# A change to a kernel

A Trainium2 kernel in raw Bass. Each change is traced through the code before it is run; then its result is given, and at the end why.

## The inputs

From the reference program:

~~~python
D_MODEL = 1024
BATCH = 1
SEQ = 256
DEPTH = 2
NORM_EPS = 1e-6
D_FF = 256 * ((8 * D_MODEL // 3 + 255) // 256)
CHUNK = 64
MIX_W = D_MODEL
M_DH = 64
M_W = MIX_W // 4
M_HEADS = M_W // M_DH
R_DH = 64
R_W = MIX_W // 4
R_HEADS = R_W // R_DH
ROPE_BASE = 10000.0
G_DH = 128
G_W = MIX_W - M_W - R_W
G_HEADS = G_W // G_DH
CONV_K = 4
IN_SIZES = (M_W, M_W, M_W, M_W, M_HEADS, M_HEADS,
            R_W, R_W, R_W, R_W,
            G_W, G_W, G_W, G_W, G_HEADS, G_HEADS)
IN_W = sum(IN_SIZES)
D_MIX = D_MODEL
GLA_HEADS = 4
GLA_WIDTH = D_MIX // 2
GLA_DV = GLA_WIDTH // GLA_HEADS
GLA_DK = GLA_DV // 2
GLA_GATE_RANK = 16
GLA_GATE_NORMALIZER = 16.0
SGU_WIDTH = D_MIX - GLA_WIDTH
SGU_GROUPS = 4
SGU_GROUP_DIM = SGU_WIDTH // SGU_GROUPS
SGU_WINDOW = 128
COL_Q = GLA_HEADS * GLA_DK
COL_K = GLA_HEADS * GLA_DK
COL_V = GLA_WIDTH
COL_R = GLA_WIDTH
COL_A = GLA_GATE_RANK
COL_SU = SGU_WIDTH
COL_SV = SGU_WIDTH
PEER_HEADS = 8
PEER_NKEYS = 128
PEER_TOPK = 16
PEER_DQ = 256
def setup_inputs(seed=0):
    out = dict(first_inputs(seed))
    for name, value in second_inputs(seed + 1).items():
        if name != "x":
            out[name + "_2"] = value
    return out
def setup_inputs(seed=0):
    import zlib
    import numpy as np
    out = dict(_drawn_inputs(seed))
    spreads = {}
    factors = {'m_i_bias': 64.0,
     'm_out_norm': 4.452,
     'r_out_norm': 4.469,
     'g_out_norm': 3.413,
     'ffn2_norm': 3.595,
     'b_gate_2': 4.482,
     'gla_norm_g_2': 7.229,
     'sgu_ln_g_2': 7.656,
     'sgu_ln_b_2': 18.335,
     'sgu_b_2': 17.37}
    for name, (base, spread) in spreads.items():
        noise = np.random.default_rng([zlib.crc32(name.encode()), seed]).standard_normal(out[name].shape)
        drawn = base * np.exp(spread * noise) if base else spread * noise
        out[name] = __import__('jax').numpy.asarray(drawn.astype(out[name].dtype))
    for name, factor in factors.items():
        out[name] = (out[name] * factor).astype(out[name].dtype)
    return out
~~~

## The kernel

This version passes the check below. Parts that the changes do not touch are left out, as marked.

~~~python
from contextlib import ExitStack
import numpy as np
import concourse.bass as bass
from concourse import mybir
# ... lines 5 to 11 stand in the diff
P = 128
D = 1024
T = 256
NB = T // P
DC = D // P
DEPTH = 2
# ... lines 18 to 20 left out
RING = 3
SPLIT = 3
NKEYS = 128
TOPK = 16
PH = 8
HK = PH * TOPK
EPS1 = 1e-6
EPS2 = 1e-5
ALPHA = (2.0 * DEPTH) ** 0.25
# ... lines 30 to 40 stand in the diff
P_FFN1, P_MIX, P_FFN2, P_Y, P_CONV = 0, 8, 16, 24, 32
P_BIAS = P_CONV + 48
P_ALOG = P_BIAS + 12
# ... lines 44 to 50 stand in the diff
               ("ttm0", 2, 2), ("bb", 2, 0), ("ttm1", 2, 2), ("tok", 0, 16), ("inv0", 2, 0), ("qsum", 1, 0), ("turn0", 2, 0),
               ("mul1", 2, 0), ("add1", 2, 0), ("bM", 2, 0), ("turn1", 2, 0),
# ... lines 53 to 58 left out
               ("yT1", 4, 0), ("wout1", 0, 4)]
# ... lines 60 to 66 stand in the diff
def plan():
# ... lines 68 to 80 left out
BASE, UNITS = plan()
def build_program(nc, x, stream, consts, consts1, levels, p1, p2, swt, wa, wgu, rows1, rows2, rows3, out):
    ctx = ExitStack()
    with ctx:
        def sem(name):
            return ctx.enter_context(nc.semaphore(name))
        def at(name, place, shape, dt=F32):
            t = nc.alloc_sbuf_tensor_at(name, shape, dt, offset=SBUF_BASE + place)
            return t[tuple(slice(0, n) for n in shape)]
        arena = at("arena", 0, [P, NKEYS * T])
        ysp = at("ysp", 0, [P, 2, 4, T], F32R)
        scratch = at("scratch", 0, [P, NKEYS * T])
        place = 4 * NKEYS * T
        ring = at("ring", place, [P, RING, 1024])
# ... lines 95 to 99 left out
        back23 = at("back23", place, [P, 2, T])
        place += 16384
# ... lines 102 to 123 stand in the diff
        st = at("st", place, [P, 32])
        moments = st[:, 24:28].rearrange("p (b s) -> p b s", b=NB)
        gmx = at("gmx", place + 128, [P, PH])
# ... lines 127 to 129 left out
        back0 = at("back0", place + 1248, [P, T])
        back = (back0, back1, back23[:, 0, :], back23[:, 1, :])
        assert SBUF_BASE + place + 1248 + 1024 <= nc.sbuf_usable_end and SBUF_BASE >= nc.sbuf_base
        W = [ctx.enter_context(nc.psum_tensor(f"work{i}", [P, 512], F32)) for i in range(4)]
        ACC = [ctx.enter_context(nc.psum_tensor(f"acc{i}", [P, 512], F32)) for i in range(4)]
        ident = cst[:, C_ID:C_ID + 128]
# ... lines 136 to 200 left out
        def over(old, pattern, start=0, **sizes):
# ... lines 202 to 239 left out
        ssq2 = area(NB, 4)
# ... lines 241 to 251 stand in the diff
        tok_taken = sem("tok_taken")
        bank_free = [sem(f"bank_free{i}") for i in range(4)]
        acc_free = sem("acc_free")
        first_in = sem("first_in")
        const_in = sem("const_in")
        x_in = [sem(f"x_in{b}") for b in range(NB)]
        rows_in = sem("rows_in")
        side_in = sem("side_in")
        dve_step = sem("dve_step")
        act_step = sem("act_step")
        pool_step = sem("pool_step")
        stored = sem("stored")
# ... lines 264 to 270 stand in the diff
        g_moved = sem("g_moved")
        acts_out = sem("acts_out")
# ... lines 273 to 279 stand in the diff
        prod_done = sem("prod_done")
        act_high = sem("act_high")
        act_low = sem("act_low")
        xsp_high = sem("xsp_high")
        rows_free = sem("rows_free")
        side_free = sem("side_free")
        named = {}
        def ev(name):
            if name not in named:
                named[name] = sem(name)
            return named[name]
# ... lines 291 to 294 left out
        class Group:
            def __init__(self, part, name):
                self.k, self.j, self.u = BASE[part, name]
            def bank(self, q):
                return W[(self.k + q) % 4]
            def claim(self, pe, q, it=0):
                n = (self.k + q) // 4
                if n > 0:
                    pe.wait_ge(bank_free[(self.k + q) % 4], n + it)
            def ready(self, eng, q):
                eng.wait_ge(job_done, self.j + q + 1)
            def ready_unit(self, eng, i, it=0):
                eng.wait_ge(unit_done, self.u + i + 1 + it)
            def free(self, ins, q):
                ins.then_inc(bank_free[(self.k + q) % 4], 1)
            def freed(self, eng, q, it=0):
                eng.wait_ge(bank_free[(self.k + q) % 4], (self.k + q) // 4 + 1 + it)
# ... lines 312 to 315 left out
        class Pairs(Group):
            def bank(self, c):
                return W[(self.k + c // 2) % 4][:, T * (c % 2):T * (c % 2) + T]
            def both(self, c):
                return W[(self.k + c // 2) % 4][:, :]
            def free(self, ins, c, n=1):
                ins.then_inc(bank_free[(self.k + c // 2) % 4], n)
# ... lines 323 to 329 stand in the diff
            def __call__(self, ins):
                ins.then_inc(self.sem, 1)
                self.n += 1
                self.eng.wait_ge(self.sem, self.n)
        class Splitter:
            def __init__(self, eng, high):
                self.eng, self.high, self.next = eng, high, 0
            def one(self, n, it=0, body=6):
                src, dst = ring[:, n % RING, :], wsp[:, n % SPLIT, :, :]
                if self.high:
                    self.eng.wait_ge(slot_loaded[n % RING], 16 * (n // RING + 1) + (16 * body // RING) * it)
                    if n >= SPLIT:
                        self.eng.wait_ge(unit_done, n - SPLIT + 1 + body * it)
                    self.eng.activation(dst[:, 0, :], src, ACT.Copy).then_inc(high_done, 1)
                else:
                    self.eng.wait_ge(high_done, n + 1 + body * it)
                    self.eng.tensor_tensor(dst[:, 1, :], src, dst[:, 0, :].bitcast(F32), ALU.subtract)\
                        .then_inc(low_done, 1)
            def upto(self, n):
                while self.next <= min(n, UNITS - 1):
                    self.one(self.next)
                    self.next += 1
# ... lines 352 to 366 left out
        def _(sp):
            sp.dma_start(h[:, 0, :], x[0:P, :]).then_inc(x_in[0], 16)
            sp.dma_start(h[:, 1, :], x[P:T, :]).then_inc(x_in[1], 16)
            sp.dma_start(cst[:, :], consts).then_inc(first_in, 16)
            sp.dma_start(pr1[:, :, :], p1.rearrange("l p n -> p l n")).then_inc(first_in, 16)
            for n in range(RING):
                sp.dma_start(ring[:, n, :], stream[n]).then_inc(slot_loaded[n], 16)
            def load(n, it=0, body=0):
                sp.wait_ge(low_done, n - RING + 1 + body * it)
                sp.dma_start(ring[:, n % RING, :], stream[bass.ds(it * body + n, 1)].rearrange("a p n -> p (a n)"))\
                  .then_inc(slot_loaded[n % RING], 16)
            def loads(a, b):
                rounds = (b - a) // RING
                if rounds > 1:
                    with sp.Fori(0, rounds) as it:
                        for n in range(a, a + RING):
                            load(n, it, RING)
# ... lines 384 to 400 stand in the diff
                U, U2, V = (Group(f"peer{l}", name) for name in ("U", "U2", "V"))
                ahead = 2 * RING
                loads(at_unit, U.u + ahead)
                full = U_FIRST // UNITS_BODY
# ... lines 405 to 440 stand in the diff
                sp.dma_start(out[P * b:P * b + P, :], h[:, b, :]).then_inc(stored, 16)
            sp.wait_ge(stored, 16 * NB)
        served = [0]
        def serve(pool, a, times=1):
            for _ in range(times):
                served[0] += 1
                pool.wait_ge(ev("square_ready"), served[0])
                pool.tensor_tensor(a, a, mhalf.broadcast_to(a.shape), ALU.pow).then_inc(ev("rsqrt_ready"), 1)
        def pool_mix1(pool, step, part, l):
# ... lines 450 to 460 left out
                ins = pool.tensor_tensor(r4[m], qk[:, :, :, half, :], table, ALU.mult)
# ... lines 462 to 467 stand in the diff
            serve(pool, ssm)
# ... lines 469 to 472 left out
        def _(pool):
            def load_rows(a, b):
# ... lines 475 to 480 stand in the diff
                serve(pool, st[:, 2:3])
                serve(pool, st[:, 3:4])
                if l == 0:
                    pool.dma_start(masks, levels[LEVELS:2 * LEVELS].rearrange("n p t -> p n t")).then_inc(const_in, 16)
                    pool.dma_start(cst1, consts1).then_inc(const_in, 16)
                    pool.dma_start(pr2[:, :, :], p2.rearrange("l p n -> p l n")).then_inc(const_in, 16)
# ... lines 487 to 497 left out
            for l in range(DEPTH):
# ... lines 499 to 525 left out
                U = Group(f"peer{l}", "U")
                first = U.u + 3
                pool.wait_ge(low_done, first)
                with pool.Fori(0, POOL_LOWS // RING) as it:
                    for n in range(first, first + RING):
# ... lines 531 to 538 stand in the diff
        @block.tensor
        def _(pe):
            PARTS = ((0, 0), (0, 1), (1, 0))
            def busy_bank(G, q, n):
                G.claim(pe, q)
                for _ in range(n):
                    pe.matmul(G.bank(q)[:, :], lhsT=xsp[:, 0, 6, 0:128],
                              rhs=xcs[:, 4, :, :].rearrange("p s t -> p (s t)"), start=True, stop=True)
# ... lines 547 to 710 left out
                def spread(name, src, first, n):
                    G = Group(part, name)
                    for q in range(2):
                        G.claim(pe, q)
                        for i in range(2):
                            r = first + 2 * q + i
                            mm = pe.matmul(G.bank(q)[:, T * i:T * i + T],
                                           lhsT=ident[0:n, r:r + 1].to_broadcast([n, P]), rhs=src[0:n, :],
                                           start=True, stop=True)
                        mm.then_inc(job_done, 1)
# ... lines 721 to 1033 left out
            def peer(part, l):
# ... lines 1035 to 1042 left out
                for b in range(NB):
                    for i in range(PH):
# ... lines 1045 to 1053 left out
                        if b and i % 2:
                            mm.then_inc(job_done, 1)
                G = Group(part, "U")
                with pe.Fori(0, U_FIRST // UNITS_BODY) as it:
                    for q in range(UNITS_BODY):
                        G.claim(pe, q, it * (UNITS_BODY // 4))
                        product_unit(G, q, G.bank(q)[:, 0:T], it * UNITS_BODY)
                for q in range(U_FIRST // UNITS_BODY * UNITS_BODY, U_FIRST):
# ... lines 1062 to 1073 stand in the diff
                    U2.claim(pe, q - U_FIRST)
                    product_unit(U2, q - U_FIRST, U2.bank(q - U_FIRST)[:, 0:T])
                    for g in range(groups_behind(q - 1), groups_behind(q)):
                        n = GROUPS * l + g
                        pe.wait_ge(oh_ready, n + 1)
                        if g >= 4:
# ... lines 1080 to 1091 stand in the diff
                    pe.wait_ge(act_low, n * 6 + (TILES + NKEYS * l + i + 1))
                    down_unit(G, i, hsp[:, i % 2, :, :], first, last, 6 * n)
# ... lines 1094 to 1109 left out
        def _(act):
            step = Chain(act, act_step)
            split = Splitter(act, True)
            def xsp_highs(part, name, gain, first=0, n=DC, dst=xsp):
                G = Group(part, name)
                for q in range(n):
                    c = first + q
                    G.ready(act, q)
                    act.activation(dst[:, 0, c, :], G.bank(q)[:, 0:T], ACT.Copy,
                                   scale=1.0 if gain is None else gain[:, c:c + 1]).then_inc(xsp_high, 1)
# ... lines 1120 to 1166 left out
                def gate(t, it=0):
                    G.freed(act, 2 * t, it)
                    if tiles + t >= 2:
                        act.wait_ge(prod_done, tiles + t - 1 + 2 * it)
                    act.activation(sil[:, t % 2, :], gsum[:, t % 2, :], ACT.Silu).then_inc(silu_done, 1)
# ... lines 1172 to 1361 left out
            def mix2(part, l):
# ... lines 1363 to 1369 left out
                for q in range(4):
                    split.upto(G.u + q + 2)
                    G.ready_unit(act, q)
                    G.free(act.activation(qkT[:, (q + 2) % 4, :], G.bank(q)[:, 0:T], ACT.Copy,
                                          scale=0.125 if q < 2 else 1.0), q)
# ... lines 1375 to 1385 left out
                def taken(g):
                    func, at = ((ACT.Copy, 0), (ACT.Silu, 512), (ACT.Gelu, 1536), (ACT.Gelu, 1024))[g]
# ... lines 1388 to 1410 left out
            def peer(part, l):
# ... lines 1412 to 1420 left out
                for q in range(4):
# ... lines 1422 to 1468 stand in the diff
                    for j in range(2, 8):
                        stage(j, it)
                        split.one(G.u + j + 1, it)
# ... lines 1472 to 1488 left out
        def _(dve):
            step = Chain(dve, dve_step)
            ts, tt, stt = dve.tensor_scalar, dve.tensor_tensor, dve.scalar_tensor_tensor
# ... lines 1492 to 1906 left out
            def mix2(part, l):
# ... lines 1908 to 2013 left out
                dve.memset(st[:, 30:31], 0.0).then_inc(ev("y_ready"), 1)
                split.upto(K.u + 21)
# ... lines 2016 to 2025 stand in the diff
                split.upto(Group(part, "tt").u + 1)
                x_lows(part, None)
                U = Group(part, "U")
# ... lines 2029 to 2093 stand in the diff
                    n = GROUPS * l + g
                    if g >= OH_SLOTS:
                        dve.wait_ge(g_done, n - OH_SLOTS + 1)
                    slot = oh[:, g % OH_SLOTS]
                    for m in range(2):
                        ins = tt(slot[:, m], iota2.unsqueeze(1).broadcast_to([P, 2, NKEYS, 2]), spread(g, m), ALU.is_equal)
                    ins.then_inc(oh_equal, 1)
                def gate_parts(g):
# ... lines 2102 to 2112 stand in the diff
                        gate_parts(g)
                    split.upto(U.u + q + 1)
# ... lines 2115 to 2140 stand in the diff
                    for j in range(2, 14):
                        gate(j + 1, it)
                        low(j, it)
# ... lines 2144 to 2150 stand in the diff
                dve.wait_ge(h_back, 16 * (l + 1))
                dve.memset(st[:, 31:32], 0.0).then_inc(side_free, 1)
# ... lines 2153 to 2199 left out
def lay_out(v):
    units = np.empty((UNITS, P, 1024), np.float32)
    first = {n: u for n, (_, _, u) in BASE.items()}
# ... lines 2203 to 2216 left out
    p2 = np.zeros((DEPTH, P, Q_N), np.float32)
    wa = np.zeros((DEPTH, P, DC, 16), np.float32)
    for l in range(DEPTH):
# ... lines 2220 to 2224 left out
        for name, at, n in (("ttk", 0, 4), ("ttv", 4, 4), ("ttq0", 8, 2), ("ttq1", 10, 2), ("ttm0", 12, 2), ("ttm1", 14, 2)):
# ... lines 2226 to 2229 left out
        for at, name in ((P_FFN1, "ffn1_norm"), (P_MIX, "mix_norm"), (P_FFN2, "ffn2_norm")):
# ... lines 2231 to 2236 left out
        gates = np.concatenate([s[4], s[5], s[14], s[15]], 1)
# ... lines 2238 to 2251 left out
        p2[l, :, Q_GAIN + 4:Q_GAIN + 8] = 1.0
        p2[l, :, Q_BG:Q_BG + 2] = v["b_gate_2"][l].reshape(2, P).T
# ... lines 2254 to 2259 stand in the diff
    rows3 = np.stack([v["sgu_ln_g_2"], v["sgu_ln_b_2"]], 1)
# ... lines 2261 to 2276 left out
~~~

## The check

Each version is built for the chip and then run in the instruction-level simulator with its race detector on. The run must end, and the outputs must be finite and agree with the reference within bounds. A version can fail by a data race, a semaphore race, a deadlock, NaN or inf, wrong values, a read of memory that it has not written, or a refusal by the build. The simulator fills memory that was never written with NaN and refuses most reads of bytes that still belong to an earlier tile.

## Change 1, to the kernel above

~~~diff
--- before.py
+++ after.py
@@ -5,7 +5,7 @@
 F32 = mybir.dt.float32
 U32 = mybir.dt.uint32
 F32R = mybir.dt.float32r
-BF16 = mybir.dt.bfloat16
+F16 = mybir.dt.float16
 ALU = mybir.AluOpType
 ACT = mybir.ActivationFunctionType
 AX_X = mybir.AxisListType.X
@@ -30,11 +30,14 @@
 LOWEST = -3.0e38
 LEVELS = 7
 UNITS_BODY = 12
-U_FIRST = 62
-POOL_LOWS = 60
-SPILLED = 126
+U_FIRST = 92
+POOL_LOWS = 27
+EXP_AT = (31, 66)
+ZEROED = 16
 OH_SLOTS = 3
-GROUPS = T // 4
+GATE_SCALE = 2.0 ** 15
+GROUPS = P // 4
+ROUND = 16 * TOPK
 C_ID, C_TRI, C_ONE, C_IOTA = 0, 128, 256, 384
 C_N = C_IOTA + 128
 C_RET, C_COS, C_SIN, C_N1 = 0, 1024, 1088, 1152
@@ -44,7 +47,8 @@
 P_W16 = P_ALOG + 4
 P_N = P_W16 + 128
 Q_GAIN, Q_BG, Q_SB, Q_K1 = 0, 8, 10, 14
-Q_N = Q_K1 + 256
+Q_TOK = Q_K1 + 256
+Q_N = Q_TOK + 1
 FFN_STAGES = [("xT", 8, 0), ("ffn", 2 * FT, 3 * FT)]
 MIX1_STAGES = [("xT", 8, 0), ("small", 1, 0), ("gT", 1, 0), ("ttk", 4, 4), ("cums", 1, 0), ("ttv", 4, 4), ("rows", 1, 0), ("ksum", 1, 0),
                ("ttq0", 2, 2), ("bg", 2, 0), ("ttq1", 2, 2), ("mcols", 1, 0), ("brow", 1, 0), ("gkk", 2, 0),
@@ -60,7 +64,7 @@
 MIX2_STAGES = [("xT", 8, 0), ("small", 1, 0), ("logg", 1, 0), ("tt", 4, 4), ("tok", 0, 16), ("diag", 2, 0)]
 MIX2_STAGES += [(f"lvl{n}", 2, 0) for n in range(LEVELS + 1)]
 MIX2_STAGES += [("gla", 2, 0), ("yT0", 4, 0), ("sgu", 2, 0), ("yT1", 4, 0), ("wout", 0, 8)]
-PEER_STAGES = [("xT", 8, 0), ("tt", 16, 16), ("score", 4, 0), ("U", U_FIRST, U_FIRST), ("selT", 2, 0),
+PEER_STAGES = [("xT", 8, 0), ("tt", 16, 16), ("score", 4, 0), ("U", U_FIRST, U_FIRST), ("selT", 1, 0),
                ("U2", NKEYS - U_FIRST, NKEYS - U_FIRST), ("V", 0, NKEYS)]
 def groups_behind(q):
     return min(GROUPS, max(0, q - U_FIRST))
@@ -102,22 +106,23 @@
         h = at("h", place, [P, NB, D])
         sc1 = at("scores", place, [P, 2048])
         rows = at("rows_sb", place + 8192, [P, 2048])
-        oh = at("one_hots", place, [P, OH_SLOTS, 4, 2, NKEYS, 2], BF16)
-        selT = at("selT", place + 8192 + 4 * 1280, [P, 5, T], BF16)
-        hits = at("hits", place + 8192 + 4 * 768, [P, 2048], BF16)
-        topf2 = at("topf2", place + 8192 + 4 * 1792, [P, 2 * PH, TOPK, 2], BF16)
+        oh = at("one_hots", place, [P, OH_SLOTS, 3, 2, NKEYS, 2], F16)
+        selT = at("selT", place + 8192 + 4 * 1280, [P, 4, P], F16)
+        acts = at("acts", place + 8192 + 4 * 1536, [P, 4, P])
+        hits = at("hits", place + 8192 + 4 * 768, [P, 2048], F16)
+        topf2 = at("topf2", place + 8192 + 4 * 1792, [P, 2 * PH, TOPK, 2], F16)
         cst = at("cst", place + 16384, [P, C_N])
-        iota2 = at("iota2", place + 16384 + 4 * C_TRI, [P, NKEYS, 2], BF16)
+        iota2 = at("iota2", place + 16384 + 4 * C_TRI, [P, NKEYS, 2], F16)
         place += 16384 + 4 * C_N
         hsp = at("hsp", place, [P, 2, 2, T], F32R)
-        acts = at("acts", place, [P, 4, T])
+        spots = at("spots", place + 2048, [P, HK], U32)
         back1 = at("back1", place + 4096, [P, T])
         topv = at("topv", place, [P, 2 * PH, TOPK])
         topi = at("topi", place + 1024, [P, 2 * PH, TOPK], U32)
         posi = at("posi", place + 3072, [P, PH, TOPK], U32)
         posa = at("posa", place + 3584, [P, PH, TOPK], U32)
-        pfa = at("pfa", place + 4096, [P, PH, TOPK], BF16)
-        pfb = at("pfb", place + 4608, [P, PH, TOPK], BF16)
+        pfa = at("pfa", place + 4096, [P, PH, TOPK], F16)
+        pfb = at("pfb", place + 4608, [P, PH, TOPK], F16)
         place += 5120
         pr2 = at("pr2", place, [P, DEPTH, Q_N])
         place += -(-4 * DEPTH * Q_N // 32) * 32
@@ -241,11 +246,10 @@
         bst = area(NB, 6)
         bag = area(NB, 2)
         qT = arena[:, 0:16 * T].rearrange("p (a t) -> p a t", a=16)
-        gates = arena[:, :].rearrange("p (j t) -> p j t", j=NKEYS)
+        gates = arena[:, :].rearrange("p (j t) -> p j t", j=NKEYS)[:, :, P:T]
         selv = rows[:, 0:3 * 2 * HK].rearrange("p (b s k) -> p b s k", b=NB, s=3)
         cand = rows[:, 768:1792].rearrange("p (h n) -> p h n", h=PH // 2)
         cand2 = rows[:, 1792:2048]
-        rest = rows[:, 1920:2048]
         slot_loaded = [sem(f"slot_loaded{i}") for i in range(RING)]
         unit_done = sem("unit_done")
         job_done = sem("job_done")
@@ -264,7 +268,10 @@
         h_saved = sem("h_saved")
         h_back = sem("h_back")
         saved = nc.dram_tensor("h_saved_dram", (P, NB, D), F32, kind="Internal").ap()
-        acts_dram = nc.dram_tensor("acts_dram", (NKEYS, P, T), F32, kind="Internal").ap()
+        second_dram = [nc.dram_tensor(f"second_dram{l}", (NKEYS * P * T, 1), F32, kind="Internal").ap() for l in range(DEPTH)]
+        second_rows = [d.rearrange("(j p t) o -> j p (t o)", j=NKEYS, p=P) for d in second_dram]
+        zeroed = sem("zeroed")
+        scattered = sem("scattered")
         oh_equal = sem("oh_equal")
         oh_ready = sem("oh_ready")
         g_done = sem("g_done")
@@ -273,7 +280,6 @@
         acts_slot = [sem(f"acts_slot{i}") for i in range(4)]
         back_in = [sem(f"back_in{i}") for i in range(4)]
         gated = sem("gated")
-        gated_last = sem("gated_last")
         high_done = sem("high_done")
         low_done = sem("low_done")
         silu_done = sem("silu_done")
@@ -323,7 +329,7 @@
             def freed(self, eng, c):
                 eng.wait_ge(bank_free[(self.k + c // 2) % 4], (self.k + c // 2) // 4 + 1 + c % 2)
         def spills(slot):
-            return len([j for j in range(U_FIRST, SPILLED) if j % 4 == slot])
+            return len([j for j in range(U_FIRST, NKEYS) if j % 4 == slot])
         class Chain:
             def __init__(self, eng, semaphore):
                 self.eng, self.sem, self.n = eng, semaphore, 0
@@ -384,17 +390,17 @@
                     a += RING * rounds
                 for n in range(a, min(b, UNITS)):
                     load(n)
-            def act_out(U, j, q, it=0):
+            def act_out(U, l, j, q, it=0):
                 U.freed(sp, q, (UNITS_BODY // 4) * it)
                 if j < U_FIRST:
-                    sp.dma_start(acts_dram[bass.ds(it * UNITS_BODY + j, 1)].rearrange("a p t -> p (a t)"),
-                                 arena[:, bass.ds(it * (UNITS_BODY * T) + j * T, T)]).then_inc(acts_out, 16)
+                    sp.dma_start(second_rows[l][bass.ds(it * UNITS_BODY + j, 1)][:, :, P:T].rearrange("a p t -> p (a t)"),
+                                 arena[:, bass.ds(it * (UNITS_BODY * T) + j * T + P, P)]).then_inc(acts_out, 16)
                 else:
-                    sp.dma_start(acts_dram[j], acts[:, j % 4, :]).then_inc(acts_slot[j % 4], 16)
-            def act_back(l, j, it=0):
+                    sp.dma_start(second_rows[l][j][:, P:T], acts[:, j % 4, :]).then_inc(acts_slot[j % 4], 16)
+            def second_back(l, j, it=0):
                 if j >= 4:
-                    sp.wait_ge(gated, SPILLED * l + j - 3 + it * UNITS_BODY)
-                sp.dma_start(back[j % 4], acts_dram[bass.ds(it * UNITS_BODY + j, 1)].rearrange("a p t -> p (a t)"))\
+                    sp.wait_ge(gated, NKEYS * l + j - 3 + it * UNITS_BODY)
+                sp.dma_start(back[j % 4], second_rows[l][bass.ds(it * UNITS_BODY + j, 1)].rearrange("a p t -> p (a t)"))\
                   .then_inc(back_in[j % 4], 16)
             at_unit = RING
             for l in range(DEPTH):
@@ -405,36 +411,38 @@
                 with sp.Fori(0, full) as it:
                     for q in range(UNITS_BODY):
                         load(U.u + ahead + q, it, UNITS_BODY)
-                        act_out(U, q, q, it)
-                for q in range(full * UNITS_BODY, SPILLED):
+                        act_out(U, l, q, q, it)
+                for q in range(full * UNITS_BODY, NKEYS - 2):
                     load(U.u + ahead + q)
                     if q < U_FIRST:
-                        act_out(U, q, q)
+                        act_out(U, l, q, q)
                     else:
-                        act_out(U2, q, q - U_FIRST)
-                    if q == SPILLED - 1:
+                        act_out(U2, l, q, q - U_FIRST)
+                    if q == NKEYS - 6:
                         sp.wait_ge(acts_out, 16 * U_FIRST * (l + 1))
-                        sp.wait_ge(ev("sel_ready"), NB * (l + 1))
-                        act_back(l, 0)
-                        act_back(l, 1)
+                        sp.wait_ge(scattered, ROUND * PH * (l + 1))
+                        second_back(l, 0)
+                        second_back(l, 1)
+                for q in range(NKEYS - 2, NKEYS):
+                    act_out(U2, l, q, q - U_FIRST)
+                sp.wait_ge(unit_done, V.u)
+                second_back(l, 2)
+                second_back(l, 3)
+                load(U.u + ahead + NKEYS - 2)
+                load(U.u + ahead + NKEYS - 1)
                 for s in range(4):
                     sp.wait_ge(acts_slot[s], 16 * (l + 1) * spills(s))
-                sp.wait_ge(unit_done, V.u)
-                act_back(l, 2)
-                act_back(l, 3)
-                load(U.u + ahead + SPILLED)
-                load(U.u + ahead + SPILLED + 1)
                 for j in range(4, 7):
-                    act_back(l, j)
-                full = (SPILLED - 7) // UNITS_BODY
+                    second_back(l, j)
+                full = (NKEYS - 7) // UNITS_BODY
                 with sp.Fori(0, full) as it:
                     for q in range(UNITS_BODY):
                         load(V.u + ahead + q, it, UNITS_BODY)
-                        act_back(l, q + 7, it)
-                for q in range(full * UNITS_BODY, SPILLED - 7):
+                        second_back(l, q + 7, it)
+                for q in range(full * UNITS_BODY, NKEYS - 7):
                     load(V.u + ahead + q)
-                    act_back(l, q + 7)
-                at_unit = V.u + ahead + SPILLED - 7
+                    second_back(l, q + 7)
+                at_unit = V.u + ahead + NKEYS - 7
             loads(at_unit, UNITS)
             for b in range(NB):
                 sp.wait_ge(ev("out_ready"), b + 1)
@@ -462,6 +470,10 @@
             step(ins)
             pool.tensor_tensor(ro[:, :, :, 0, :], r4[0], r4[1], ALU.subtract)
             pool.tensor_tensor(ro[:, :, :, 1, :], r4[2], r4[3], ALU.add).then_inc(ev("rope_ready"), 1)
+            to_clear = second_dram[l].rearrange("(r k p t) o -> r p k (t o)", r=ZEROED, p=P, t=T)
+            for r in range(ZEROED):
+                pool.dma_start(to_clear[r][:, :, 0:P], back0[:, 0:P].unsqueeze(1).broadcast_to([P, NKEYS // ZEROED, P]))\
+                    .then_inc(zeroed, 16)
             pool.wait_ge(ev("conv_silu"), 3 * l + 3)
             pool.wait_ge(ev("egb_ready"), 4 * l + 4)
             pool.tensor_tensor(qe, cT[:, 0:4, 128:256], egb, ALU.mult).then_inc(ev("qe_ready"), 1)
@@ -475,6 +487,7 @@
                 pool.dma_start(rows[:, 0:a.shape[0]], a.partition_broadcast(P)).then_inc(rows_in, 16)
                 pool.dma_start(rows[:, 1024:1024 + b.shape[0]], b.partition_broadcast(P)).then_inc(rows_in, 16)
             step = Chain(pool, pool_step)
+            step(pool.memset(back0, 0.0))
             pool.memset(eps1, EPS1)
             step(pool.memset(mhalf, -0.5))
             for l in range(DEPTH):
@@ -531,8 +544,20 @@
                         pool.wait_ge(high_done, n + 1 + RING * it)
                         dst = wsp[:, n % SPLIT, :, :]
                         pool.tensor_tensor(dst[:, 1, :], ring[:, n % RING, :], dst[:, 0, :].bitcast(F32), ALU.subtract)                            .then_inc(low_done, 1)
+                pool.wait_ge(zeroed, 16 * ZEROED * (l + 1))
+                pool.wait_ge(ev("sel_ready"), NB * l + 1)
+                for i in range(PH):
+                    if PH * l + i:
+                        pool.wait_ge(scattered, ROUND * (PH * l + i))
+                    for n in range(TOPK * i, TOPK * i + TOPK):
+                        pool.indirect_dma_start(out=second_dram[l], in_=selv[:, 0, 2, n:n + 1], in_offset=None,
+                                                out_offset=bass.IndirectOffsetOnAxis(spots[:, n:n + 1], 0),
+                                                compute_op=ALU.add).then_inc(scattered, 16)
+                pool.wait_ge(scattered, ROUND * PH * (l + 1))
                 pool.wait_ge(g_done, GROUPS * (l + 1))
                 pool.dma_start(h, saved).then_inc(h_back, 16)
+                for s in range(4):
+                    pool.wait_ge(acts_slot[s], 16 * (l + 1) * spills(s))
                 load_rows(rows2[2 * l + 2, 0], rows2[2 * l + 2, 1])
                 serve(pool, moments[:, 0, 1:2])
                 serve(pool, moments[:, 1, 1:2])
@@ -1062,12 +1087,11 @@
                     G.claim(pe, q)
                     product_unit(G, q, G.bank(q)[:, 0:T])
                 G = Group(part, "selT")
-                for b in range(NB):
-                    G.claim(pe, b)
-                    pe.wait_ge(ev("sel_ready"), NB * (l + 1))
-                    for s in range(3):
-                        mm = pe.transpose(G.bank(b)[:, 128 * s:128 * s + 128], selv[:, b, s, :], ident)
-                    mm.then_inc(job_done, 1)
+                G.claim(pe, 0)
+                pe.wait_ge(ev("sel_ready"), NB * (l + 1))
+                for s in range(3):
+                    mm = pe.transpose(G.bank(0)[:, 128 * s:128 * s + 128], selv[:, 1, s, :], ident)
+                mm.then_inc(job_done, 1)
                 acc_claim(pe, part)
                 U2 = Group(part, "U2")
                 for q in range(U_FIRST, NKEYS):
@@ -1080,12 +1104,11 @@
                             pe.wait_ge(g_moved, n - 3)
                         slot = oh[:, g % OH_SLOTS]
                         for t in range(4):
-                            for m in (1, 2, 3):
+                            for m in (1, 2):
                                 mm = pe.matmul(ACC[g % 4][:, 128 * t:128 * t + 128], lhsT=slot[:, 0, t // 2, :, t % 2],
-                                               rhs=slot[:, m, t // 2, :, t % 2], start=(m == 1), stop=(m == 3))
+                                               rhs=slot[:, m, t // 2, :, t % 2], start=(m == 1), stop=(m == 2))
                         mm.then_inc(g_done, 1)
                 G = Group(part, "V")
-                busy_bank(G, 0, 11)
                 pe.wait_ge(g_moved, GROUPS * (l + 1))
                 def value_unit(i, first, last, it=None):
                     n = 0 if it is None else it
@@ -1422,47 +1445,50 @@
                     G.ready(act, q)
                     G.free(act.activation(sc1[:, 512 * q:512 * q + 512], G.bank(q)[:, :], ACT.Copy), q)
                 G, U2 = Group(part, "U"), Group(part, "U2")
-                with act.Fori(0, U_FIRST // UNITS_BODY) as it:
-                    for q in range(UNITS_BODY):
-                        split.one(G.u + q + 3, it, UNITS_BODY)
-                        G.ready_unit(act, q, it * UNITS_BODY)
-                        G.free(act.activation(arena[:, bass.ds(it * (UNITS_BODY * T) + q * T, T)],
-                                              G.bank(q)[:, 0:T], ACT.Gelu), q)
-                split.next = G.u + U_FIRST // UNITS_BODY * UNITS_BODY + 3
-                for b in range(NB):
+                def activate(q, it=0):
+                    split.one(G.u + q + 3, it, UNITS_BODY)
+                    G.ready_unit(act, q, it * UNITS_BODY)
+                    G.free(act.activation(arena[:, bass.ds(it * (UNITS_BODY * T) + q * T, T)], G.bank(q)[:, 0:T], ACT.Gelu), q)
+                def exponentials(b):
                     act.wait_ge(ev("smx_ready"), NB * l + b + 1)
                     act.activation(selv[:, b, 2, :], selv[:, b, 2, :], ACT.Exp).then_inc(ev("smx_exp"), 1)
-                for q in range(U_FIRST // UNITS_BODY * UNITS_BODY, U_FIRST):
-                    split.upto(G.u + q + 3)
-                    G.ready_unit(act, q)
-                    G.free(act.activation(arena[:, q * T:q * T + T], G.bank(q)[:, 0:T], ACT.Gelu), q)
+                def activate_all(first, last):
+                    rounds = (last - first) // UNITS_BODY
+                    with act.Fori(0, rounds) as it:
+                        for q in range(first, first + UNITS_BODY):
+                            activate(q, it)
+                    for q in range(first + rounds * UNITS_BODY, last):
+                        activate(q)
+                activate_all(0, EXP_AT[0])
+                exponentials(0)
+                activate_all(*EXP_AT)
+                exponentials(1)
+                activate_all(EXP_AT[1], U_FIRST)
+                split.next = G.u + U_FIRST + 3
                 V = Group(part, "V")
                 def stage(j, it=0):
-                    act.wait_ge(gated, it * 6 + (SPILLED * l + min(j, SPILLED - 1) + 1))
-                    if j == 0:
-                        for s in range(2):
-                            act.wait_ge(acts_slot[s], 16 * spills(s) * (l + 1))
-                    if j == 1:
-                        act.wait_ge(gated_last, (NKEYS - SPILLED) * (l + 1))
+                    act.wait_ge(gated, it * 6 + (NKEYS * l + j + 1))
                     if j >= 2:
                         V.ready_unit(act, j - 2, it * 6)
                     act.activation(hsp[:, j % 2, 0, :], arena[:, bass.ds(it * (6 * T) + j * T, T)], ACT.Copy)\
                        .then_inc(act_high, 1)
                 for q in range(U_FIRST, NKEYS):
                     i = q - U_FIRST
-                    if q == NKEYS - 1:
-                        stage(0)
                     split.upto(G.u + q + 3)
                     U2.ready_unit(act, i)
                     if i >= 4:
                         act.wait_ge(acts_slot[q % 4], 16 * (spills(q % 4) * l + i // 4))
-                    U2.free(act.activation(acts[:, q % 4, :], U2.bank(i)[:, 0:T], ACT.Gelu), i)
+                    act.activation(arena[:, q * T:q * T + P], U2.bank(i)[:, 0:P], ACT.Gelu)
+                    U2.free(act.activation(acts[:, q % 4, :], U2.bank(i)[:, P:T], ACT.Gelu), i)
+                    if q == NKEYS - 2:
+                        stage(0)
                     for g in range(groups_behind(q - 1), groups_behind(q)):
                         if g == 0:
                             act.wait_ge(acts_out, 16 * U_FIRST * (l + 1))
                         act.wait_ge(g_done, GROUPS * l + g + 1)
                         act.activation(gates[:, :, 4 * g:4 * g + 4],
-                                       ACC[g % 4][:, :].rearrange("p (t j) -> p j t", t=4), ACT.Copy).then_inc(g_moved, 1)
+                                       ACC[g % 4][:, :].rearrange("p (t j) -> p j t", t=4), ACT.Copy,
+                                       scale=1.0 / GATE_SCALE).then_inc(g_moved, 1)
                 stage(1)
                 G = V
                 with act.Fori(0, 20) as it:
@@ -2016,10 +2042,12 @@
                 xsp_lows(part, "yT1", yg[:, l, :], 4, 4)
                 split.upto(Group(part, "wout").u + DC)
                 layer_norm(3 * l + 2, part, (Group(part, "wout"), DC - 1))
-            def top16(vals, idx, src, tmp):
+            def top16(vals, idx, src, tmp, between=None):
                 step(dve.max(vals[:, 0:8], src))
                 step(dve.max_index(idx[:, 0:8], vals[:, 0:8], src))
                 step(dve.match_replace(tmp, vals[:, 0:8], src, LOWEST))
+                if between is not None:
+                    between()
                 step(dve.max(vals[:, 8:16], tmp))
                 step(dve.max_index(idx[:, 8:16], vals[:, 8:16], tmp))
             def peer(part, l):
@@ -2029,65 +2057,101 @@
                 split.upto(U.u + 2)
                 for q in range(4):
                     Group(part, "score").freed(dve, q)
-                for b in range(NB):
-                    for half in range(2):
-                        heads = range(PH // 2 * half, PH // 2 * (half + 1))
-                        for i in heads:
-                            for m in range(2):
-                                c = 128 * m
-                                src = ACC[i // 2][:, 256 * (i % 2) + c:256 * (i % 2) + c + 128] if b == 0 \
-                                    else sc1[:, 256 * i + c:256 * i + c + 128]
-                                top16(topv[:, 2 * i + m, :], topi[:, 2 * i + m, :], src, cand2[:, 0:128])
-                        pairs = topv[:, PH * half:PH * (half + 1), :].rearrange("p (h m) k -> p h m k", m=2)
-                        step(tt(cand.rearrange("p h (a c) -> p h a c", a=TOPK),
-                                pairs[:, :, 0, :].unsqueeze(3).broadcast_to([P, PH // 2, TOPK, TOPK]),
-                                pairs[:, :, 1, :].unsqueeze(2).broadcast_to([P, PH // 2, TOPK, TOPK]), ALU.add))
-                        for i in heads:
-                            top16(selv[:, b, 2, 16 * i:16 * i + 16], posi[:, i, :], cand[:, i % (PH // 2), :], cand2)
-                    if b == 0:
-                        dve.memset(st[:, 31:32], 0.0).then_inc(acc_free, 1)
+                def low_next(n=1):
+                    split.upto(split.next + n - 1)
+                def first_choice(b, i, m):
+                    c = 128 * m
+                    src = sc1[:, 256 * i + c:256 * i + c + 128] if b else \
+                        ACC[i // 2][:, 256 * (i % 2) + c:256 * (i % 2) + c + 128]
+                    top16(topv[:, 2 * i + m, :], topi[:, 2 * i + m, :], src, cand2[:, 0:128])
+                def pair_sums(half):
+                    pairs = topv[:, PH * half:PH * (half + 1), :].rearrange("p (h m) k -> p h m k", m=2)
+                    step(tt(cand.rearrange("p h (a c) -> p h a c", a=TOPK),
+                            pairs[:, :, 0, :].unsqueeze(3).broadcast_to([P, PH // 2, TOPK, TOPK]),
+                            pairs[:, :, 1, :].unsqueeze(2).broadcast_to([P, PH // 2, TOPK, TOPK]), ALU.add))
+                def second_choice(b, i, between=None):
+                    top16(selv[:, b, 2, 16 * i:16 * i + 16], posi[:, i, :], cand[:, i % (PH // 2), :], cand2, between)
+                def places():
                     step(dve.tensor_copy(topf2, topi.unsqueeze(3).broadcast_to([P, 2 * PH, TOPK, 2])))
                     step(ts(posa, posi, 4, None, ALU.logical_shift_right))
                     step(ts(posi, posi, 15, None, ALU.bitwise_and))
                     step(dve.tensor_copy(pfa, posa))
                     step(dve.tensor_copy(pfb, posi))
-                    for m, place in ((0, pfa), (1, pfb)):
-                        at_k = place.rearrange("p h (k r) -> p (h k) r", r=2).unsqueeze(2).broadcast_to([P, PH * TOPK // 2, TOPK, 2])
-                        step(tt(hits.rearrange("p (k c r) -> p k c r", c=TOPK, r=2), at_k,
-                                iota2[:, 0:TOPK, :].unsqueeze(1).broadcast_to([P, PH * TOPK // 2, TOPK, 2]), ALU.is_equal))
-                        h3 = hits.rearrange("p (h k c) -> p h k c", h=PH, k=TOPK // 2)
-                        step(tt(h3, h3, topf2.rearrange("p (h m) c r -> p h m (c r)", m=2)[:, :, m, :].unsqueeze(2)
-                                .broadcast_to([P, PH, TOPK // 2, 2 * TOPK]), ALU.mult))
-                        step(dve.tensor_reduce(selv[:, b, m, :].rearrange("p (k r) -> p k r", r=2),
-                                               hits.rearrange("p (k c r) -> p k r c", c=TOPK, r=2), AX_X, ALU.add))
-                    g3 = selv[:, b, 2, :].rearrange("p (h k) -> p h k", h=PH)
+                def look_up(b, m, between):
+                    at_k = (pfa, pfb)[m].rearrange("p h (k r) -> p (h k) r", r=2).unsqueeze(2)\
+                        .broadcast_to([P, PH * TOPK // 2, TOPK, 2])
+                    step(tt(hits.rearrange("p (k c r) -> p k c r", c=TOPK, r=2), at_k,
+                            iota2[:, 0:TOPK, :].unsqueeze(1).broadcast_to([P, PH * TOPK // 2, TOPK, 2]), ALU.is_equal))
+                    h3 = hits.rearrange("p (h k c) -> p h k c", h=PH, k=TOPK // 2)
+                    step(tt(h3, h3, topf2.rearrange("p (h m) c r -> p h m (c r)", m=2)[:, :, m, :].unsqueeze(2)
+                            .broadcast_to([P, PH, TOPK // 2, 2 * TOPK]), ALU.mult))
+                    between()
+                    step(dve.tensor_reduce(selv[:, b, m, :].rearrange("p (k r) -> p k r", r=2),
+                                           hits.rearrange("p (k c r) -> p k r c", c=TOPK, r=2), AX_X, ALU.add))
+                    between()
+                def by_head(b):
+                    return selv[:, b, 2, :].rearrange("p (h k) -> p h k", h=PH)
+                def less_the_first(b):
+                    g3 = by_head(b)
                     step(dve.tensor_copy(gmx[:, 0:PH], g3[:, :, 0:1].rearrange("p h k -> p (h k)")))
                     tt(g3, g3, gmx[:, 0:PH].unsqueeze(2).broadcast_to([P, PH, TOPK]), ALU.subtract)\
                         .then_inc(ev("smx_ready"), 1)
-                    dve.wait_ge(ev("smx_ready"), NB * l + b + 1)
-                for b in range(NB):
-                    g3 = selv[:, b, 2, :].rearrange("p (h k) -> p h k", h=PH)
+                def gates_of(b):
+                    g3 = by_head(b)
                     dve.wait_ge(ev("smx_exp"), NB * l + b + 1)
                     step(dve.tensor_reduce(gmx[:, 0:PH], g3, AX_X, ALU.add))
                     step(dve.reciprocal(gmx[:, 0:PH], gmx[:, 0:PH]))
                     tt(g3, g3, gmx[:, 0:PH].unsqueeze(2).broadcast_to([P, PH, TOPK]), ALU.mult)\
                         .then_inc(ev("sel_ready"), 1)
-                    dve.wait_ge(ev("sel_ready"), NB * l + b + 1)
+                for half in range(2):
+                    for i in range(PH // 2 * half, PH // 2 * (half + 1)):
+                        for m in range(2):
+                            first_choice(0, i, m)
+                    pair_sums(half)
+                    for i in range(PH // 2 * half, PH // 2 * (half + 1)):
+                        second_choice(0, i)
+                dve.memset(st[:, 31:32], 0.0).then_inc(acc_free, 1)
+                places()
+                for m in range(2):
+                    look_up(0, m, lambda: None)
+                less_the_first(0)
+                step(stt(selv[:, 0, 0, :], selv[:, 0, 1, :], 128.0, selv[:, 0, 0, :], ALU.mult, ALU.add))
+                step(ts(spots, selv[:, 0, 0, :], 256.0, pr2[:, l, Q_TOK:Q_TOK + 1], ALU.mult, ALU.add))
                 split.next = U.u + 3 + POOL_LOWS
                 dve.wait_ge(low_done, split.next)
+                for i in range(PH // 2):
+                    for m in range(2):
+                        low_next()
+                        first_choice(1, i, m)
+                    if i == 0:
+                        gates_of(0)
+                for half in range(2):
+                    low_next()
+                    pair_sums(half)
+                    for i in range(PH // 2 * half, PH // 2 * (half + 1)):
+                        low_next()
+                        second_choice(1, i, low_next if i % 2 else None)
+                    if half == 0:
+                        for i in range(PH // 2, PH):
+                            for m in range(2):
+                                low_next()
+                                first_choice(1, i, m)
+                low_next()
+                places()
+                for m in range(2):
+                    low_next()
+                    look_up(1, m, low_next)
+                less_the_first(1)
+                low_next(3)
+                gates_of(1)
                 split.upto(U.u + U_FIRST + 1)
                 S = Group(part, "selT")
-                for b in range(NB):
-                    t = slice(128 * b, 128 * b + 128)
-                    S.ready(dve, b)
-                    dve.tensor_copy(selT[:, 0:2, t], S.bank(b)[:, 0:256].rearrange("p (s t) -> p s t", s=2))
-                    g = S.bank(b)[:, 256:384]
-                    step(dve.tensor_copy(selT[:, 2, t], g))
-                    step(tt(rest, g, selT[:, 2, t], ALU.subtract))
-                    step(dve.tensor_copy(selT[:, 3, t], rest))
-                    step(tt(rest, rest, selT[:, 3, t], ALU.subtract))
-                    step(dve.tensor_copy(selT[:, 4, t], rest))
-                    S.free(dve.memset(st[:, 31:32], 0.0), b)
+                S.ready(dve, 0)
+                dve.tensor_copy(selT[:, 0:2, :], S.bank(0)[:, 0:256].rearrange("p (s t) -> p s t", s=2))
+                g = S.bank(0)[:, 256:384]
+                step(ts(selT[:, 2, :], g, GATE_SCALE, None, ALU.mult))
+                step(stt(selT[:, 3, :], g, GATE_SCALE, selT[:, 2, :], ALU.mult, ALU.subtract))
+                S.free(dve.memset(st[:, 31:32], 0.0), 0)
                 def spread(g, m):
                     return selT[:, m, 4 * g:4 * g + 4].rearrange("p (a t) -> p a t", a=2).unsqueeze(2)                        .broadcast_to([P, 2, NKEYS, 2])
                 def one_hot(g):
@@ -2102,11 +2166,11 @@
                     n = GROUPS * l + g
                     dve.wait_ge(oh_equal, n + 1)
                     slot = oh[:, g % OH_SLOTS]
-                    for m in (2, 3, 1):
-                        ins = tt(slot[:, m], slot[:, 1], spread(g, {1: 2, 2: 3, 3: 4}[m]), ALU.mult)
+                    for m in (2, 1):
+                        ins = tt(slot[:, m], slot[:, 1], spread(g, {2: 2, 1: 3}[m]), ALU.mult)
                     ins.then_inc(oh_ready, 1)
                 one_hot(0)
-                for q in range(U_FIRST + 1, NKEYS):
+                for q in range(U_FIRST + 1, NKEYS - 2):
                     for g in range(groups_behind(q - 1), groups_behind(q)):
                         if g + 1 < GROUPS:
                             one_hot(g + 1)
@@ -2115,26 +2179,23 @@
                 U2 = Group(part, "U2")
                 V = Group(part, "V")
                 def gate(j, it=0):
-                    dve.wait_ge(back_in[j % 4], 16 * len([i for i in range(SPILLED) if i % 4 == j % 4]) * l
-                                + 16 * (j // 4 + 1) + 48 * it)
+                    dve.wait_ge(back_in[j % 4], 16 * (NKEYS // 4) * l + 16 * (j // 4 + 1) + 48 * it)
                     a = arena[:, bass.ds(it * (12 * T) + j * T, T)]
                     tt(a, a, back[j % 4], ALU.mult).then_inc(gated, 1)
-                def gate_last(j):
-                    U2.freed(dve, j - U_FIRST)
-                    a = arena[:, j * T:j * T + T]
-                    tt(a, a, acts[:, j % 4, :], ALU.mult).then_inc(gated_last, 1)
                 def low(j, it=0):
                     dve.wait_ge(act_high, it * 12 + (TILES + NKEYS * l + j + 1))
                     tt(hsp[:, j % 2, 1, :], arena[:, bass.ds(it * (12 * T) + j * T, T)],
                        hsp[:, j % 2, 0, :].bitcast(F32), ALU.subtract).then_inc(act_low, 1)
                 dve.wait_ge(g_moved, GROUPS * (l + 1))
                 gate(0)
-                for j in range(SPILLED, NKEYS):
-                    gate_last(j)
+                split.upto(V.u - 1)
+                gate(1)
+                split.upto(V.u)
                 low(0)
-                gate(1)
                 split.upto(V.u + 1)
                 low(1)
+                for q in range(NKEYS - 4, NKEYS):
+                    U2.freed(dve, q - U_FIRST)
                 split.upto(V.u + 2)
                 gate(2)
                 with dve.Fori(0, 10) as it:
@@ -2144,7 +2205,7 @@
                         split.one(V.u + j + 1, it, 12)
                 split.next = V.u + 123
                 for j in range(122, 128):
-                    if j + 1 < SPILLED:
+                    if j + 1 < NKEYS:
                         gate(j + 1)
                     low(j)
                     split.upto(V.u + j + 1)
@@ -2254,6 +2315,7 @@
         p2[l, :, Q_SB:Q_SB + 4] = v["sgu_b_2"][l].T
         p2[l, :, Q_K1:Q_K1 + 128] = v["peer_k1_2"][l].T
         p2[l, :, Q_K1 + 128:Q_K1 + 256] = v["peer_k2_2"][l].T
+        p2[l, :, Q_TOK] = np.arange(P)
     swt = np.ascontiguousarray(v["sgu_w_2"].transpose(0, 3, 1, 2))
     rows2 = np.stack([np.stack([v["ln_in_g_2"], v["ln_in_b_2"]])] +
                      [np.stack([v[f"ln{n}_g_2"][l], v[f"ln{n}_b_2"][l]]) for l in range(DEPTH) for n in (1, 2)])
~~~

### Trace

1. Diff, in order.
- Bfloat16 becomes float16. `U_FIRST` becomes 92, `POOL_LOWS` 27, `GROUPS` 32; `selT` becomes a one-bank stage.
- `oh` has 3 planes, `selT` is [P,4,P], `acts` moves into the `rows` bytes, and `spots` is new.
- `gates` covers tokens 128..255 only. `second_dram[l]` replaces `acts_dram`. `zeroed` and `scattered` are new; `gated_last` goes.
- SP: half-row spills and 128 returns.
- Pool: clears from `back0`, 128 scatters per layer, and `acts_slot` waits.
- PE: one transpose bank, two matmuls per token, no `busy_bank`.
- ACT: `activate_all`, exponentials at 31 and 66, arena and `acts` writes.
- DVE: block 0 first, block 1 interleaved with lows, `spots`, scaled gates.
- Host: `Q_TOK`.

2. Does `oh` reach live bytes? It is 3*3*512*2 = 9216 B from `place`, so it covers `rows` columns 0..255, that is `selv[:,0,0]` and `selv[:,0,1]`. The scatter reads `selv[:,0,2,n]`, columns 256..383, starting at byte 8192+1024 = 9216. They touch but do not overlap, and `spots` was computed earlier.

3. `acts` is columns 1536..2047, over the tails of `hits` and `cand` and over all of `topf2` and `cand2`. ACT writes it after U2 unit 0, which PE issues behind `pe.wait_ge(ev("sel_ready"), NB * (l + 1))`; DVE has finished those reads by then. `selT` ends at column 1536. `load_rows` comes after all four `acts_slot` waits.

4. `spots` is bytes 2048..2559 of the `hsp` area, inside `hsp[:,1,0]`. `stage(1)` writes that after `gated` reaches 128l+2. `gate(1)` needs `back_in[1]`, and SP issues that return after `sp.wait_ge(scattered, ROUND * PH * (l + 1))`. Ordered. For `pr2`, 4*2*271 = 2168 rounds to 2176, as 2160 did.

5. Indices: the matmul puts selector 0 on the partition and selector 1 on j. `spots` is (s1*128+s0)*256+token, which matches `(j p t)`. The maximum is 4194303, exact in fp32. In one head the 16 experts of a token differ and tokens differ, so one round names no element twice. Heads are separated by the wait at 256 per round.

6. Product: the arena's first half holds activations and `back` holds scattered gates. The second half holds gates and `back` holds spilled activations. Gates times 2^15 stay at or below 32768 in float16; the residual plane is added and ACT divides by `GATE_SCALE`. `gate_parts` forms plane 2 before overwriting plane 1. Values are consistent.

7. Splitter progress: pool lows cover U.u+3..29. Before `gates_of(0)` DVE lows 30 and 31. ACT's last activation before `exponentials(0)`, q=30, makes high 33, needing low 30 and unit 30. Both exist. Before `less_the_first(1)` the `low_next` calls number 8+7+8+7+1+6 = 37, so lows reach 66. Activation 65 makes high 68 and needs low 65. Low 66 needs high 66, made at q=63. No cycle.

8. Tail: SP at q=122 issues returns 0 and 1. ACT finishes `g_moved` at q=124. DVE has lowered 126, runs `gate(0)`, then low 127. ACT at q=126 makes high 129 (load at SP q=123 needs low 126), then `stage(0)`. ACT q=127 needs load 130, which needs low 127, already met. Low 128 precedes `low(0)`, and high 128 comes from q=125. Return 6 needs `gate(2)`, whose return 2 was issued after `unit_done` V.u. It advances.

9. Steady part: `back_in` rises by 48 per 12 gates, and 128/4 = 32 returns per slot per layer. SP returns q+7 run to 127 over 121 trips, and loads end at V.u+126 with `at_unit` V.u+127. `spills` is 9 per slot. Counts agree.

10. Late arena halves: ACT writes first halves for q=125..127 after the last `g_moved`. DVE waits `U2.freed` for the last four units before `gate(2)`; the increments sit on the later ACT instruction of each pair. Removing `busy_bank` drops a claim and 11 matmuls, and PE still waits for `g_moved` before V.

11. Is the clear ordered with the scatter? `pool_mix1` clears `second_dram[l]` with 16 DMAs, each adding 16 to one `zeroed`. Pool has two separate `for l in range(DEPTH)` loops, the U group in the second. Clearing sits with the first model's mix, so both layers' 32 DMAs, total 512, appear to be issued before layer 0's scatter. The call lines themselves are left out.

12. The layer 0 wait is `pool.wait_ge(zeroed, 16 * ZEROED * (l + 1))`, that is 256 of 512. No printed line waits at 256 between the two sets of clears. The Trainium skill's DMA page says that DMAs in flight sharing a semaphore can fill each other's count, and that one queue does not order completion. So layer 1's increments can meet this wait while a layer 0 clear is unfinished.

13. Consequence on bytes: an unfinished layer 0 clear could erase a scattered gate. Also `second_back(0, 0)` overwrites `back0`, the source of layer 1's clears, with no full 512 wait before it. Does `back0` hold zero when layer 1 clears? Yes in issue order, as both clears precede any return. Actual timing puts them much earlier, so numbers would likely be right; only a detector that treats completions as unordered objects.

14. Scatter against SP spills: both write `second_dram[l]` concurrently, but columns 0..127 against 128..255, disjoint by element. That closes if accesses are tracked by address.

15. Weighing: allocation, values and progress close. What remains is the half-count wait on `zeroed`, met by increments of two layers' clears, with the `back0` overwrite as its data side. The semaphore form is met first. The forecast is a semaphore race, with real doubt because the DMAs lie far apart in time.

Verdict before the run: it fails with a semaphore race (chance of passing: 50 in 100).

### Result

The version passed the check. It also gave the right result on a Trainium2 chip.

## Why change 1 passed

A near version failed with a data race:

~~~text
RaceCondition: Single-core race (core 0)
WRITE(rows_sb_58) without proper synchronization with prior op READ(acts_61) that updates acts_slot2 to 128, but this WRITE only waited on acts_slot2 >= 96. Both are SDMA packets (numbered per (queue, engine) ring, over the whole run, in the order their producers registered them): prior is packets on HWDGE queue of SP (qSPDynamicHW) engines 0,1,2,3,4,5,6,7,8,9,10,11,12,13,14,15 (#643 on engine 0); current is packets on SWDGE queue 0 (qPoolDynamic) engines 0,1,2,3,4,5,6,7,8,9,10,11,12,13,14,15 (#177 on engine 0): different DMA queues, and nothing but a waited semaphore orders packets across que [cut]
[cut]
~~~

From that version to this one:

~~~diff
--- before.py
+++ after.py
@@ -557,4 +557,6 @@
                 pool.wait_ge(g_done, GROUPS * (l + 1))
                 pool.dma_start(h, saved).then_inc(h_back, 16)
+                for s in range(4):
+                    pool.wait_ge(acts_slot[s], 16 * (l + 1) * spills(s))
                 load_rows(rows2[2 * l + 2, 0], rows2[2 * l + 2, 1])
                 serve(pool, moments[:, 0, 1:2])
~~~

`acts` now sits at `place + 8192 + 4 * 1536`, which is columns 1536..2047 of `rows`. The second DMA of `load_rows` writes `rows` from column 1024 on and covers it. SP's spill DMAs still read `acts` while Pool runs ahead. In the earlier kernel `acts` lay in the `hsp` area, so this reload could not touch it.

`spills(2)` counts 94, 98, up to 126, nine spills, so layer 0 ends at 144. Without the added loop, the latest point in U2 that Pool's printed waits reached before this reload was `pool.wait_ge(g_done, GROUPS * (l + 1))`. Group 31 is issued at q = 124 after PE waits `g_moved` for group 27. ACT moves that group at q = 120, and its last slot 2 wait before that is at q = 118: 16 * (26 // 4) = 96. This matches the message's 96. The unordered read that brings `acts_slot2` to 128 is the eighth spill, j = 122.

The added `pool.wait_ge(acts_slot[s], 16 * (l + 1) * spills(s))` asks for 144 on each slot in layer 0 and 288 in layer 1, the full totals. The deciding rule is in the message: only a waited semaphore orders packets of different DMA queues. The DMA page agrees that only the full count means completion.

The trace in hindsight. Steps 12, 13 and 15 went wrong. They turned `pool.wait_ge(zeroed, 16 * ZEROED * (l + 1))` into the forecast. The count is as stated, but no search was made for other orderings on the same Pool queue.

Step 13 says `second_back(0, 0)` overwrites `back0` with nothing to finish layer 1's clears. Printed code says otherwise: SP first waits `sp.wait_ge(scattered, ROUND * PH * (l + 1))`. By the DMA page an increment lands only after all earlier writes of its SDMA engine, and SWDGE increments come from all 16, so the clears have landed.

For the first scatter, a later DMA on the same queue whose completion is waited for may play that part for layer 0's clears, such as a `rows_in` load; its place and the wait on it are not printed. The `const_in` DMAs cannot, because Pool issues them at the start of its first loop, before any printed place where `pool_mix1` could be called. The passing version keeps the shared count and drew no message. A race there on the chip is neither shown nor excluded.

Step 3 did reach the real risk and its wait, but gave it one sentence and step 15 did not weigh it. Step 5 has a harmless slip: `Q_TOK` ends at 127, so the largest value in `spots` is 16383 * 256 + 127 = 4194175, and 4194303 is the last row of the table; both are exact in fp32.

To carry over. When a DMA source buffer is moved onto bytes that another queue reloads, check that the reload waits for the full count of every slot's semaphore. Before calling a partial count on a shared SWDGE semaphore a fault, look for later completions on the same queue that already order the data.
